# Rework of the output tail: second-half RMS factor, scaling order, and the split of the final residual adds and stores across engines

A Trainium2 kernel in raw Bass, reviewed for correctness before it was run.

## The reference

~~~python
import jax, jax.numpy as jnp
from jax import lax
import numpy as np
D_MODEL = 2048
BATCH = 1
SEQ = 512
DEPTH = 1
GRID_W = 64
CTX_LEN = 256
D_MIX = D_MODEL
D_FOURIER = D_MIX // 2
N_FOURIER_GROUPS = 4
FOURIER_GROUP = D_FOURIER // N_FOURIER_GROUPS
D_LRU = D_MIX - D_FOURIER
N_LRU_HEADS = 8
LRU_HEAD = D_LRU // N_LRU_HEADS
LRU_CONV = 4
LRU_C = 8.0
D_FF = 5632
FFN_CONV = 3
N_MOD = 6
EPS = 1e-6
POS_BASE = 10000.0
kernel_name = "hybrid_fourier_rglru_dit_block"
def rms_norm(x, g):
    xf = x.astype(jnp.float32)
    y = xf * lax.rsqrt(jnp.mean(xf * xf, axis=-1, keepdims=True) + EPS)
    return (y * g.astype(jnp.float32)).astype(x.dtype)
def depthwise_conv(x, w, b, left):
    k_w = w.shape[0]
    n = x.shape[1]
    xp = jnp.pad(x, ((0, 0), (left, k_w - 1 - left), (0, 0)))
    y = b
    for k in range(k_w):
        y = y + xp[:, k:k + n] * w[k]
    return y
def grid_pos_embed(n_tokens, dtype):
    rows = n_tokens // GRID_W
    row = jnp.repeat(jnp.arange(rows, dtype=jnp.float32), GRID_W)
    col = jnp.tile(jnp.arange(GRID_W, dtype=jnp.float32), rows)
    quarter = D_MODEL // 4
    freqs = POS_BASE ** (-jnp.arange(quarter, dtype=jnp.float32) / quarter)
    def enc(p):
        ang = p[:, None] * freqs[None, :]
        return jnp.concatenate([jnp.sin(ang), jnp.cos(ang)], axis=-1)
    return jnp.concatenate([enc(row), enc(col)], axis=-1).astype(dtype)
def modulation(cond, w_ada, b_ada):
    m = jax.nn.silu(cond) @ w_ada + b_ada
    return [t[:, None, :] for t in jnp.split(m, N_MOD, axis=-1)]
def modulate(h, shift, scale):
    return h * (1 + scale) + shift
def mixer_inputs(h, w_in, conv_w, conv_b):
    proj = h @ w_in
    u_f, u_x, u_g = jnp.split(proj, [D_FOURIER, D_FOURIER + D_LRU], axis=-1)
    x_c = depthwise_conv(u_x, conv_w, conv_b, LRU_CONV // 2)
    return u_f, x_c, u_g
def lru_coeffs(x_c, w_a, b_a, w_x, b_x, lam):
    bsz, n, _ = x_c.shape
    xh = x_c.reshape(bsz, n, N_LRU_HEADS, LRU_HEAD)
    r = jax.nn.sigmoid((jnp.einsum('blhi,hij->blhj', xh, w_a).reshape(bsz, n, D_LRU) + b_a).astype(jnp.float32))
    i = jax.nn.sigmoid((jnp.einsum('blhi,hij->blhj', xh, w_x).reshape(bsz, n, D_LRU) + b_x).astype(jnp.float32))
    log_a = LRU_C * r * jax.nn.log_sigmoid(lam.astype(jnp.float32))
    a = jnp.exp(log_a)
    inp = jnp.sqrt(-jnp.expm1(2.0 * log_a)) * i * x_c.astype(jnp.float32)
    return a, inp
def linear_scan(a, b, h0, reverse):
    if h0 is not None:
        if reverse:
            b = b.at[:, -1].add(a[:, -1] * h0)
        else:
            b = b.at[:, 0].add(a[:, 0] * h0)
    def combine(e1, e2):
        a1, b1 = e1
        a2, b2 = e2
        return a1 * a2, a2 * b1 + b2
    _, h = lax.associative_scan(combine, (a, b), reverse=reverse, axis=1)
    return h
def bi_rglru(x_c, w_a, b_a, w_x, b_x, lam, h0_fwd, h0_bwd):
    a_f, i_f = lru_coeffs(x_c, w_a[0], b_a[0], w_x[0], b_x[0], lam[0])
    h_f = linear_scan(a_f, i_f, h0_fwd, reverse=False)
    a_b, i_b = lru_coeffs(x_c, w_a[1], b_a[1], w_x[1], b_x[1], lam[1])
    h_b = linear_scan(a_b, i_b, h0_bwd, reverse=True)
    return h_f, h_b
def fourier_mix(u_f, w_f, b_f):
    bsz, n, _ = u_f.shape
    ug = u_f.reshape(bsz, n, N_FOURIER_GROUPS, FOURIER_GROUP).astype(jnp.float32)
    f = jnp.fft.fft2(ug, axes=(1, 3), norm="ortho").real.astype(u_f.dtype)
    y = jnp.einsum('blgc,gcd->blgd', f, w_f).reshape(bsz, n, D_FOURIER)
    return y + b_f
def mixer_output(u_f, h_f, h_b, u_g, w_f, b_f, w_out):
    y_fourier = fourier_mix(u_f, w_f, b_f)
    y_lru = (h_f + h_b).astype(u_g.dtype) * jax.nn.gelu(u_g, approximate=True)
    return jnp.concatenate([y_fourier, y_lru], axis=-1) @ w_out
def conv_ffn(h, w_up, conv_w, conv_b, w_down):
    up = depthwise_conv(h @ w_up, conv_w, conv_b, FFN_CONV // 2)
    g, v = jnp.split(up, 2, axis=-1)
    return (jax.nn.gelu(g, approximate=True) * v) @ w_down
def setup_inputs(seed: int = 0) -> dict:
    key = jax.random.key(seed)
    ks = jax.random.split(key, 32)
    f32 = jnp.float32
    nrm = lambda k, shape, s: jax.random.normal(k, shape, f32) * s
    u = jax.random.uniform(ks[16], (DEPTH, 2, D_LRU), f32, 0.9, 0.999)
    a_base = u ** (1.0 / LRU_C)
    lam = jnp.log(a_base) - jnp.log1p(-a_base)
    return {
        "x": nrm(ks[0], (BATCH, SEQ, D_MODEL), 1.0),
        "c": nrm(ks[1], (BATCH, D_MODEL), 1.0),
        "ctx": nrm(ks[2], (BATCH, CTX_LEN, D_MODEL), 1.0),
        "c_ctx": nrm(ks[3], (D_MODEL,), 1.0),
        "w_ada": nrm(ks[4], (DEPTH, D_MODEL, N_MOD * D_MODEL), 0.5 * D_MODEL ** -0.5),
        "b_ada": nrm(ks[5], (DEPTH, N_MOD * D_MODEL), 0.01),
        "g_mix_pre": 1.0 + nrm(ks[6], (DEPTH, D_MODEL), 0.02),
        "g_mix_post": 1.0 + nrm(ks[7], (DEPTH, D_MODEL), 0.02),
        "g_ffn_pre": 1.0 + nrm(ks[8], (DEPTH, D_MODEL), 0.02),
        "g_ffn_post": 1.0 + nrm(ks[9], (DEPTH, D_MODEL), 0.02),
        "w_in": nrm(ks[10], (DEPTH, D_MODEL, D_FOURIER + 2 * D_LRU), D_MODEL ** -0.5),
        "conv_lru_w": nrm(ks[11], (DEPTH, LRU_CONV, D_LRU), LRU_CONV ** -0.5),
        "conv_lru_b": nrm(ks[12], (DEPTH, D_LRU), 0.01),
        "w_rec_gate": nrm(ks[13], (DEPTH, 2, N_LRU_HEADS, LRU_HEAD, LRU_HEAD), LRU_HEAD ** -0.5),
        "b_rec_gate": nrm(ks[14], (DEPTH, 2, D_LRU), 0.01),
        "w_in_gate": nrm(ks[15], (DEPTH, 2, N_LRU_HEADS, LRU_HEAD, LRU_HEAD), LRU_HEAD ** -0.5),
        "b_in_gate": nrm(ks[17], (DEPTH, 2, D_LRU), 0.01),
        "lru_lambda": lam,
        "w_fourier": nrm(ks[18], (DEPTH, N_FOURIER_GROUPS, FOURIER_GROUP, FOURIER_GROUP), FOURIER_GROUP ** -0.5),
        "b_fourier": nrm(ks[19], (DEPTH, D_FOURIER), 0.01),
        "w_out": nrm(ks[20], (DEPTH, D_MIX, D_MODEL), D_MIX ** -0.5),
        "w_up": nrm(ks[21], (DEPTH, D_MODEL, 2 * D_FF), D_MODEL ** -0.5),
        "conv_ffn_w": nrm(ks[22], (DEPTH, FFN_CONV, 2 * D_FF), FFN_CONV ** -0.5),
        "conv_ffn_b": nrm(ks[23], (DEPTH, 2 * D_FF), 0.01),
        "w_down": nrm(ks[24], (DEPTH, D_FF, D_MODEL), D_FF ** -0.5),
    }
def reference(x, c, ctx, c_ctx, w_ada, b_ada, g_mix_pre, g_mix_post, g_ffn_pre, g_ffn_post,
              w_in, conv_lru_w, conv_lru_b, w_rec_gate, b_rec_gate, w_in_gate, b_in_gate,
              lru_lambda, w_fourier, b_fourier, w_out, w_up, conv_ffn_w, conv_ffn_b, w_down):
    n_lat = x.shape[1]
    x = x + grid_pos_embed(n_lat, x.dtype)[None]
    for l in range(DEPTH):
        last = l == DEPTH - 1
        sh1, sc1, gt1, sh2, sc2, gt2 = modulation(c, w_ada[l], b_ada[l])
        csh1, csc1, cgt1, csh2, csc2, cgt2 = modulation(c_ctx[None], w_ada[l], b_ada[l])
        lru_p = (w_rec_gate[l], b_rec_gate[l], w_in_gate[l], b_in_gate[l], lru_lambda[l])
        hc = modulate(rms_norm(ctx, g_mix_pre[l]), csh1, csc1)
        uf_c, xc_c, ug_c = mixer_inputs(hc, w_in[l], conv_lru_w[l], conv_lru_b[l])
        hf_c, hb_c = bi_rglru(xc_c, *lru_p, None, None)
        hx = modulate(rms_norm(x, g_mix_pre[l]), sh1, sc1)
        uf_x, xc_x, ug_x = mixer_inputs(hx, w_in[l], conv_lru_w[l], conv_lru_b[l])
        hf_x, hb_x = bi_rglru(xc_x, *lru_p, hf_c[:, -1], hb_c[:, 0])
        y_x = mixer_output(uf_x, hf_x, hb_x, ug_x, w_fourier[l], b_fourier[l], w_out[l])
        x = x + gt1 * rms_norm(y_x, g_mix_post[l])
        hx2 = modulate(rms_norm(x, g_ffn_pre[l]), sh2, sc2)
        x = x + gt2 * rms_norm(conv_ffn(hx2, w_up[l], conv_ffn_w[l], conv_ffn_b[l], w_down[l]), g_ffn_post[l])
        if not last:
            y_c = mixer_output(uf_c, hf_c, hb_c, ug_c, w_fourier[l], b_fourier[l], w_out[l])
            ctx = ctx + cgt1 * rms_norm(y_c, g_mix_post[l])
            hc2 = modulate(rms_norm(ctx, g_ffn_pre[l]), csh2, csc2)
            ctx = ctx + cgt2 * rms_norm(conv_ffn(hc2, w_up[l], conv_ffn_w[l], conv_ffn_b[l], w_down[l]), g_ffn_post[l])
    return x
_drawn_inputs = setup_inputs
def setup_inputs(seed=0):
    import zlib
    import numpy as np
    out = dict(_drawn_inputs(seed))
    spreads = {}
    factors = {'ctx': 5.817,
     'b_ada': 4.136,
     'g_mix_pre': 7.998,
     'g_mix_post': 8.0,
     'g_ffn_pre': 24.392,
     'g_ffn_post': 31.977,
     'conv_lru_b': 8.0,
     'b_rec_gate': 64.0,
     'b_in_gate': 64.0,
     'b_fourier': 64.0,
     'conv_ffn_b': 49.079}
    for name, (base, spread) in spreads.items():
        noise = np.random.default_rng([zlib.crc32(name.encode()), seed]).standard_normal(out[name].shape)
        drawn = base * np.exp(spread * noise) if base else spread * noise
        out[name] = __import__('jax').numpy.asarray(drawn.astype(out[name].dtype))
    for name, factor in factors.items():
        out[name] = (out[name] * factor).astype(out[name].dtype)
    return out
~~~

## The kernel before

This version passed the check below.

Parts that the change does not touch are left out, as marked.

~~~python
from contextlib import ExitStack
import numpy as np
import concourse.bass as bass
from concourse import mybir
F32 = mybir.dt.float32
F32R = mybir.dt.float32r
ALU = mybir.AluOpType
ACT = mybir.ActivationFunctionType
ds = bass.ds
P = 128
D = 2048
KT = D // P
L = 512
C = 256
GRID = 64
HEADS = 8
GROUPS = 4
GW = 256
FT = 5632 // P
CH = 4
UNIT = 8 * P
NFREQ = L // 2 + 2
EPS = 1e-6
RING = 5
SLOT0 = 8
UX, UG = {0: (0, 7), 1: (0, 7)}, {0: (0, 7), 1: (0, 7)}
# ... lines 27 to 29 left out
UF = [SLOT0 + 4 * 6 + 2 * n for n in range(2 * GROUPS)]
OUT_H = {}
# ... lines 32 to 35 left out
FIRST = 3
FFN0 = OUT_H[KT - 1][1] + 1
UP = {}
# ... lines 39 to 42 left out
DOWN, DOWN_UNITS, DOWN_TILE, TILES_IN, TILES_BY, WIDTH = {}, {}, {}, {}, {}, {}
# ... lines 44 to 65 left out
TILES = _t
LAST_DOWN = _n
for _u in range(KT // 2):
    DOWN_TILE[LAST_DOWN + _u] = TILES + 2 * _u + 2
UNITS = LAST_DOWN + KT // 2
KEPT = 4
H = L // 2
QUADS = ((0, 1), (2, 3), (4, 5), (6, 7))
KICK = 0
SETS = 3
WSUM = {UP[_p] + _w: 4 * (_p - CH) + _w for _p in range(CH, FT) for _w in range(4)}
NSUM = 3 * 2 * P
ASIDE = 16
SLOT, BEFORE, TURN = [], [], []
for _n in range(UNITS):
    SLOT.append(_n % RING)
    BEFORE.append(_n - (4 if R0 <= _n < R0 + 4 and SLOT[-1] < RING - 1 else RING))
    TURN.append(SLOT.count(SLOT[-1]))
LAST = [(_m, 0, L) for _m in range(4)] + [(_m, 0, H) for _m in range(4, KT)] + [(_m, H, L) for _m in range(4, KT)]
SPLIT = KT
SUM_BANK = (4, 0, 1, 2, 3, 6)
BY_PE = 2 * len(SUM_BANK)
COUNT = {}
for _n in range(UNITS):
    COUNT[_n] = _n + 1 - sum(_d <= _n for _d in DOWN_TILE)
AFTER_OUT = {0: (), 1: (), 2: (OUT_H[4][1],), 3: OUT_H[5]}
for _m in range(4, KT):
    AFTER_OUT[_m] = (OUT_H[_m][0] + 4, OUT_H[_m][0] + 5)
AFTER_OUT[KT - 2] = (FFN0, FFN0 + 1)
AFTER_OUT[KT - 1] = (FFN0 + 2,)
NADA = 8
A0UNITS = KT // 2
A0SLOTS = 12
ASLOTS = 3
ACOL = 1024
COLS = (0, 1, 2, 4, 3, 6, 7)
STRIPS = 5
EARLY = 8
STRIPS_AT = {OUT_H[4][1]: (0, 1)}
for _i in range(2, EARLY):
    STRIPS_AT[OUT_H[_i + 5][0]] = (_i,)
FFN_ADA = 5
ADA_RING = []
# ... lines 109 to 114 left out
CROSS_AT = ((), (), (), (), (0, 1), (2, 3), (4, 5), (6, 7), (8,), (9,), (10,), (11,), (12,), (13,), (14,), ())
ADA_SLOT = (4, 4, 4, 4, 0, 4, 4, 4)
ADA_FREE = (0, 1, 2, 0, 3, 5, 6)
SUM_AFTER = {7: 2, 11: 3}
TAKE_AT = {8: 2, 12: 3}
ADA_OUT = (0, 0, 2, 3, 3, 3, 3, 3, 3, 4, 4, 3, 3, 3, 2, 0)
ADA_LOAD = (44, 47, 54, 62, 70)
ADA_PAIRS = range(CH + 2, CH + 2 + 2 * KT)
FFN_SUM = {CH + 2 + KT: 5, CH + 2 + 2 * KT: 6}
PAR = {}
NPAR = 0
# ... lines 126 to 130 left out
LATE = {}
NCONV = NLATE = 0
for _name, _n in (("ffn_conv_w", 3 * 2 * FT), ("ffn_conv_b", 2 * FT), ("row_pos", 8 * (L // GRID)), ("col_pos", 8 * GRID)):
    LATE[_name] = (NLATE, _n)
    NLATE += _n
    if _name == "ffn_conv_b":
        NCONV = NLATE
NPOS = NLATE - NCONV
# ... lines 139 to 146 left out
def build(nc, x1_d, acc_d, x_t, ctx_t, par_d, late_d, stream, ada0, adabg, gates_d, tabs_d, wf_d, out_t):
    ctx = ExitStack()
    with ctx:
        def sem(name):
            return ctx.enter_context(nc.semaphore(name))
        def sbuf(stack, name, shape, dt=F32, side=None):
            return stack.enter_context(nc.sbuf_tensor(name, shape, dt, side=side))
# ... lines 154 to 173 left out
        def lcol(t, name, a=0, n=None, first=0):
            at, width = LATE[name]
            return t[:, ds(at + a - first, width if n is None else n)]
        def tile(t, k, a=0, b=L):
            return t[:, ds(k * L + a, b - a)]
        ones, ident, pick, quarters = pcol("ones"), pcol("ident"), pcol("pick"), pcol("quarters")
# ... lines 180 to 286 left out
        def stage(i):
            return quarters_of[:, 2 * i:2 * i + 2, 1, :]
        def in_stage(tile):
            return tile.rearrange("p (two l) -> p two l", two=2)
        def x1_back(k):
            return (late_raw if k < KT // 2 else x0)[:, KT // 2 + k % 8, :]
        def x1_two(k):
            at = KT // 2 + k % 8
            return (late_raw if k < KT // 2 else x0)[:, at:at + 2, H:L]
        def last_square_home(i):
            _, a0, a1 = LAST[i]
            if i < SPLIT:
# ... lines 299 to 319 left out
        bank = [ctx.enter_context(nc.psum_tensor(f"bank{i}", [P, 512], F32)) for i in range(8)]
# ... lines 321 to 389 left out
        UG_BANK = [1, 6, 1, 1, 1, 1, 1, 1]
        UF_BANK = [0, 1, 3, 2, 4, 0, 1, 3]
        M_BANK, P_BANK, Y_BANK = (6, 7), (5, 2), ((5, 2), (6, 7))
        OUT_BANK = (0, 1, 3, 4)
# ... lines 394 to 402 left out
        def _(sp):
# ... lines 404 to 436 left out
            def load_sums(i):
                sp.dma_start(acc[:, ds(4 * i * L, 4 * L)].rearrange("p (k l) -> p k l", k=4), acc_d[:, 4 * i:4 * i + 4, :]).then_inc(quarter_in[i], 16)
            def load_first_sums():
                sp.wait_ge(*used(UP[FT - 1] + 1))
# ... lines 441 to 459 left out
                    for i in STRIPS_AT[n]:
                        load_strip(i)
                if n == FFN0 + 3:
                    load_late_strips()
                if n - FFN0 in (6, 8, 9, 11):
                    i = (6, 8, 9, 11).index(n - FFN0)
                    sp.wait_ge(h2_pre, 4 * i + 4)
                    sp.dma_start(x1_d[:, 4 * i:4 * i + 4, :], x1[:, 4 * i:4 * i + 4, :]).then_inc(x1_kept, 16)
            sp.wait_ge(x1_kept, 16 * 4)
            for i, half_of in enumerate((late_raw, x0)):
                sp.dma_start(half_of[:, KT // 2:KT, :], x1_d[:, 8 * i:8 * i + 8, :]).then_inc(x1_in_again, 16)
            for k in range(KT):
                sp.wait_ge(out_pool, k + 1)
                sp.dma_start(out_t[:, k, 0:H], x1_back(k)[:, 0:H]).then_inc(stored, 16)
            def store_two(i):
                sp.wait_ge(out_copied, i + 1)
                sp.dma_start(out_t[:, 2 * i:2 * i + 2, H:L], x1_two(2 * i)).then_inc(stored, 16)
            def store_one(k):
                sp.wait_ge(out_ready, k - BY_PE + 1)
                sp.dma_start(out_t[:, k, H:L], x1_back(k)[:, H:L]).then_inc(stored, 16)
            store_two(0)
            store_two(2)
            store_one(12)
            store_one(13)
            store_one(14)
            store_two(4)
            store_one(15)
            sp.wait_ge(stored, 16 * (KT + len(SUM_BANK) + KT - BY_PE))
        @block.gpsimd
        def _(pool):
            def load_ada(first, stop):
                for q in range(first, stop):
                    slot, _, before = ADA_RING[q]
                    if before >= 0:
                        pool.wait_ge(ada_eaten, before + 1)
                    if q == FFN_ADA * KT:
                        pool.wait_ge(ada_eaten, q)
                    pool.dma_start(ada_raw(slot), adabg[COLS[q // KT] * KT + q % KT]).then_inc(ada_in[slot], 16)
            def load_wf(g):
                pool.wait_ge(m_done, g)
                pool.dma_start(wf_raw[:, :, :], wf_d[g]).then_inc(wf_in, 16)
            pool.wait_ge(turned, NADA)
            pool.wait_ge(mod_made, NADA)
            load_ada(0, 19)
            pool.wait_ge(*used(UX[7][1]))
            for n in range(2):
                pool.dma_start(chan_raw[:, n, :], tabs_d[n, :, 0:2 * GW]).then_inc(chan_in, 16)
            pool.dma_start(wf_raw[:, :, :], wf_d[0]).then_inc(wf_in, 16)
            load_ada(19, 31)
            pool.wait_ge(head_done, HEADS)
            for n in range(2):
                pool.dma_start(tok_raw[:, n, :], tabs_d[2 + n]).then_inc(tok_in, 16)
            load_wf(1)
            load_ada(31, 33)
# ... lines 514 to 516 left out
            load_ada(35, 44)
            pool.wait_ge(yc_ready, KT)
            pool.dma_start(late_par[:, :], late_d).then_inc(late_in, 16)
            for i in range(4):
                pool.dma_start(x1[:, 4 * i:4 * i + 4, :], x_t[:, 4 * i:4 * i + 4, :]).then_inc(tile_moved[i], 16)
                load_ada(ADA_LOAD[i], ADA_LOAD[i + 1])
            def add_down(t, m, first):
                pool.wait_ge(down_added, t + 1)
                if first:
                    pool.dma_start(in_stage(acc_d[:, m, :]), stage(t % 4)).then_inc(tile_moved[t % 4], 16)
                else:
                    pool.wait_ge(tile_moved[t % 4], 16 + 16 * (t // 4))
                    pool.dma_start(in_stage(acc_d[:, m, :]), stage(t % 4), accum_op=ALU.add).then_inc(tile_moved[t % 4], 16)
            taken, block = 0, FFN_ADA * KT + 1
            load_ada(ADA_LOAD[4], block)
            for n in range(FIRST, FT):
                for m, blocks in DOWN[n]:
                    add_down(taken, m, blocks[0][0] == 0)
                    taken += 1
                if n in ADA_PAIRS and block < len(COLS) * KT:
                    load_ada(block, block + 1)
                    block += 1
            pool.wait_ge(x1_in_again, 32)
            for k in range(KT):
                pool.wait_ge(tail_scaled, k + 1)
                x = x1_back(k)[:, 0:H]
                nc.gpsimd.tensor_tensor(x, x, tile(acc, k, 0, H), ALU.add).then_inc(out_pool, 1)
        @block.scalar
        def _(act):
            chain = Chain(act, act_chain)
            a = nc.scalar
            def hi(*units):
                for n in units:
                    act.wait_ge(*raw_sem(n))
                    if n in WSUM:
                        act.wait_ge(blocks_summed, sum(u <= n for u in WSUM))
                        a.activation(hi_unit(n), raw_unit(n), ACT.Copy)
                        raw, high, _ = sums_of(n)
                        a.activation(high, raw, ACT.Copy).then_inc(hi_done, 1)
                    else:
                        a.activation(hi_unit(n), raw_unit(n), ACT.Copy).then_inc(hi_done, 1)
            def square(dst, src, n, fewer=0):
                if n > 1:
                    act.wait_ge(sq_added, n - 1 + fewer)
                a.activation(dst, src, ACT.Square).then_inc(sq_done, 1)
            def std(b, rms):
                a.activation(rms, b[:, 0:rms.shape[-1]], ACT.Sqrt, bias=eps[:, :], scale=1.0 / D).then_inc(std_done, 1)
            act.wait_ge(par_in, 16)
            a.activation(csil[:, :], pcol("cond"), ACT.Sigmoid).then_inc(csig_done, 1)
            chain.step(a.activation(decay[:, 0, :], pcol("lam"), ACT.Abs))
            chain.wait()
            a.activation(decay[:, 1, :], decay[:, 0, :], ACT.Exp, scale=-1.0).then_inc(exp_lam, 1)
            act.wait_ge(csil_done, 2)
            a.activation(tot[:, 20:24], pcol("ones", 0, 4), ACT.Sqrt)
            for k in range(KT):
# ... lines 572 to 574 left out
                elif k >= 6:
                    act.wait_ge(sq_added, k - 5)
                a.activation(sq_home(k), x0[:, k, :], ACT.Square).then_inc(sq_done, 1)
            def square_c(k):
                if k % 8 == 0:
# ... lines 580 to 610 left out
            def gelu(h):
                if h < 2:
                    act.wait_ge(first_ug, h + 1)
                else:
                    act.wait_ge(*used(UG[h][1]))
                a.activation(tile(y_lru, h), bank[UG_BANK[h]][:, :], ACT.Gelu_apprx_tanh).then_inc(gelu_done, 1)
            def seeds(h):
                taps, bias = pcol("lru_conv_w", h * 4 + 2, 1), pcol("lru_conv_b", h, 1)
# ... lines 619 to 621 left out
                bx, bc = ux_bank(h)
                a.activation(xc[:, h % 2, C:C + L], bx[:, :], ACT.Identity, bias=bias, scale=taps).then_inc(xc_seed, 1)
                a.activation(xc[:, h % 2, 0:C], bc[:, 0:C], ACT.Identity, bias=bias, scale=taps).then_inc(xc_seed, 1)
            def sigmoids(h, d):
                act.wait_ge(gates_done, 2 * h + d + 1)
# ... lines 627 to 636 left out
            def exps(h):
# ... lines 638 to 645 left out
                for d in range(2):
                    a.activation(lru_r[:, d, :], lru_r[:, d, :], ACT.Exp,
                                 scale=decay[:, 2, 2 * h + d:2 * h + d + 1]).then_inc(exp_done, 1)
            def roots(h):
                for d in range(2):
                    act.wait_ge(gap_done, 2 * h + d + 1)
                    a.activation(lru_u[:, d, :], lru_u[:, d, :], ACT.Sqrt).then_inc(root_done, 1)
            def copy_uf(n):
                act.wait_ge(*used(UF[n] + 1))
                a.activation(tile(y_four, n), bank[UF_BANK[n]][:, :], ACT.Copy).then_inc(uf_copied, 1)
            def round_wf(g):
                act.wait_ge(wf_in, 16 * g + 16)
# ... lines 658 to 772 left out
            def out_tile(m):
                act.wait_ge(*used(OUT_H[m][1]))
                b = bank[OUT_BANK[m % 4]]
                if m == KT - 1:
                    a.activation(tile(acc, m), b[:, :], ACT.Copy).then_inc(y_copied, 1)
                square(sq1[:, 0, :], b[:, :], KT + 2 * m)
                if m > 0:
                    act.wait_ge(sq_added, KT + 2 * m)
                a.activation(sq1[:, 1, :], b[:, :], ACT.Square, scale=gain_y[:, m:m + 1]).then_inc(sq_done, 1)
                if m < KT - 1:
                    a.activation(tile(acc, m), b[:, :], ACT.Copy).then_inc(y_copied, 1)
            act.wait_ge(yc_ready, KT)
            act.wait_ge(z_scale, 1)
# ... lines 786 to 788 left out
            act.wait_ge(sums_y, 1)
            a.activation(tot[:, 4:8], bank[7][:, 0:4], ACT.Sqrt, bias=eps[:, :], scale=1.0 / D).then_inc(std_done, 1)
            act.wait_ge(x1_total, 1)
            a.activation(tot[:, 12:16], tot[:, 8:12], ACT.Sqrt, bias=eps[:, :], scale=1.0 / D).then_inc(std_done, 1)
            act.wait_ge(late_in, 16)
            for k in range(KT):
                shift = mod_x[:, 3 * KT + k:3 * KT + k + 1]
                act.wait_ge(h2_pre, k + 1)
                a.activation(h_hi[:, k, :], tile(acc, k), ACT.Identity, bias=shift).then_inc(h2_rounded, 1)
                hi(*AFTER_H2.get(k, ()))
                if k == 3:
                    act.wait_ge(strip_used, KT)
                    a.activation(ada_acc1[:, 0:2 * P], bank[2][:, 0:2 * P], ACT.Copy).then_inc(strip_copied, 1)
            def seed(src, dst, at, done):
                a.activation(dst, src, ACT.Identity, bias=lcol(late_par, "ffn_conv_b", at, 1),
                             scale=lcol(late_par, "ffn_conv_w", at * 3 + 1, 1)).then_inc(done, 1)
            def round_act(q):
                a.activation(act_hi[:, q, :], cg[:, q % 2, :], ACT.Copy).then_inc(ffn_round, 1)
            def round_t(half):
                q0 = 4 * half
                act.wait_ge(t_made, half + 1)
                if half == 0:
                    act.wait_ge(x1_kept, 16 * 4)
# ... lines 812 to 835 left out
            def gelu_of(n):
                act.wait_ge(conv_g, n + 1)
                a.activation(cg[:, n % 2, :], cg[:, n % 2, :], ACT.Gelu_apprx_tanh).then_inc(ffn_gelu, 1)
            def round_first(half):
                q0 = 4 * half
                act.wait_ge(*used(UP[FIRST] + 1 + 2 * half))
                a.activation(first_of_two(h_hi[:, 2 * q0:2 * q0 + 8, :]), quarters_of[:, q0:q0 + 4, 1, :], ACT.Copy).then_inc(t_rounded, 1)
            def copy_first(n):
# ... lines 844 to 883 left out
            hi(UP[CH] + 2)
            take_down(FIRST, 9, 10, 11)
            for n in range(CH, FT):
                u = UP[n]
                seeds_of(n - 1)
                hi(u + 3)
                gelu_of(n - 1)
                hi(u + 4, u + 5)
                round_of(n - 1)
                hi(u + 6)
                copy_first(n)
                for unit in DOWN_UNITS[n]:
                    tiles = TILES_IN[unit]
                    take_down(n, *tiles[:len(tiles) // 2])
                    hi(unit + 3)
                    take_down(n, *tiles[len(tiles) // 2:])
            def tail_root(half):
                act.wait_ge(totals, half + 1)
                rms, b = (cv[:, H:L], bank[5][:, 0:H]) if half else (tot[:, 0:2], bank[4][:, 0:2])
                a.activation(rms, b, ACT.Sqrt, bias=eps[:, :], scale=1.0 / D).then_inc(std_done, 1)
            seeds_of(FT - 1)
            gelu_of(FT - 1)
            act.wait_ge(ffn_prod, FT)
            round_act(CH - 1)
            hi(LAST_DOWN + 3)
            act.wait_ge(ffn_split, FT)
            hi(LAST_DOWN + 4, LAST_DOWN + 5)
            for i, (m, a0, a1) in enumerate(LAST):
                act.wait_ge(down_added, TILES + i + 1)
                if i < SPLIT:
                    square(last_square_home(i), tile(acc, m, a0, a1), i + 3 * KT, -2)
                else:
                    act.wait_ge(sq_added, 3 * KT + (13, 14, 15, 15, 16, 17)[(i - SPLIT) // 2])
                    a.activation(last_square_home(i), tile(acc, m, a0, a1), ACT.Square).then_inc(sq_done, 1)
                if i in (3, 5):
                    hi(LAST_DOWN + 6 + (i - 3) // 2)
                if i == SPLIT:
# ... lines 921 to 929 left out
        def _(pe):
# ... lines 931 to 938 left out
            for k in range(6):
                pe.wait_ge(sq_done, k + 1)
                t.matmul(bank[0][:, :], ones, sq_home(k), start=k == 0, stop=False).then_inc(sq_added, 1)
            for i in range(5):
                pe.wait_ge(sq_paired, i + 1)
                t.matmul(bank[0][:, :], ones, sq_home(7 + 2 * i), start=False, stop=i == 4).then_inc(sq_added, 2)
            def ada_unit(u):
                i, slot = u % A0UNITS, u % A0SLOTS
# ... lines 947 to 963 left out
            def add_c(k):
                pe.wait_ge(csq_done, k + 1)
                t.matmul(bank[1][:, 0:C], ones, csq_home(k), start=k == 0, stop=k == KT - 1).then_inc(csq_added, 1)
            for k in range(8):
                add_c(k)
# ... lines 969 to 1018 left out
            inputs_of_two(KT - 1)
            def half(out, n, which):
                pe.wait_ge(lo_done, n + 1)
                for j in range(8):
# ... lines 1023 to 1206 left out
            for m in range(4, KT):
                pe.wait_ge(sq_done, KT + 2 * (m - 4) + 2)
                pe.wait_ge(y_copied, m - 3)
                for which in range(2):
# ... lines 1211 to 1213 left out
                if m in SUM_AFTER:
                    sum_ada(SUM_AFTER[m], bank[5])
            def token_sums(ss, b, start, stop):
                for j in range(4):
                    mm = t.matmul(b[:, j:j + 1], ss[:, P * j:P * j + P], ones[:, 0:1], start=start and j == 0, stop=stop and j == 3)
                return mm
            def spread_tokens(diag, b):
                t.matmul(b[:, :], ones, diag, start=True, stop=True).then_inc(spread, 1)
            last = KT + 2 * KT
            pe.wait_ge(sq_added, last - 2)
            token_sums(ss1, bank[7], True, False)
            pe.wait_ge(y_copied, KT - 1)
            token_sums(ss_z, bank[1], True, False)
            pe.wait_ge(sq_done, last - 1)
            token_sums(sq1[:, 0, :], bank[7], False, True).then_inc(sums_y, 1)
            pe.wait_ge(sq_done, last)
            token_sums(sq1[:, 1, :], bank[1], False, True).then_inc(sums_z, 1)
            pe.wait_ge(xz_added, KT)
            token_sums(ss_xz, bank[6], True, True).then_inc(sums_xz, 1)
            pe.wait_ge(ada_read, FFN_ADA - 1)
            pe.wait_ge(diag_made, 1)
            spread_tokens(ss1[:, :], bank[5])
            pe.wait_ge(diag_made, 2)
            spread_tokens(ss_z[:, :], bank[6])
            def first_pairs(kg, pairs, which=range(4)):
# ... lines 1239 to 1337 left out
                else:
                    pe.wait_ge(sum_v, n - CH)
                down(n, TILES_BY[n - 1], 4)
            def last_down(i, ks):
                m, a0, a1 = LAST[i]
                for k in ks:
                    mm = three(bank[LAST_BANK(i)][:, 0:a1 - a0], *block_of(LAST_DOWN + m // 2, CH * (m % 2) + k), act_hi[:, k, a0:a1],
                               act_lo[:, k, a0:a1], k == 0, k == CH - 1)
                if k == CH - 1:
                    mm.then_inc(down_done, 1)
            def tail_totals():
                pe.wait_ge(sq_added, 3 * KT - 2 + SPLIT)
                for j in range(2):
                    mm = t.matmul(bank[4][:, j:j + 1], ss2[:, ds(P * j, P)], ones[:, 0:1], start=True, stop=True)
                mm.then_inc(totals, 1)
            def tail_spread():
                pe.wait_ge(diag_made, 3)
                t.matmul(bank[6][:, 0:H], ones, cv[:, 0:H], start=True, stop=True).then_inc(spread, 1)
            def tail_last_totals():
                pe.wait_ge(sq_added, 3 * KT + 18)
                t.matmul(bank[5][:, 0:H], ones, ss2[:, H:L], start=True, stop=False)
                t.matmul(bank[5][:, 0:H], ones, ss_last[:, 0:H], start=False, stop=False)
                t.matmul(bank[5][:, 0:H], ones, ss_last[:, H:L], start=False, stop=False)
                pe.wait_ge(sq_done, 3 * KT + len(LAST) - 1)
                t.matmul(bank[5][:, 0:H], ones, last_square_home(len(LAST) - 2), start=False, stop=False)
                pe.wait_ge(sq_done, 3 * KT + len(LAST))
                t.matmul(bank[5][:, 0:H], ones, last_square_home(len(LAST) - 1), start=False, stop=True).then_inc(totals, 1)
            def residual_first(i):
                b = SUM_BANK[i]
                pe.wait_ge(x1_in_again, 32)
                if b == 4:
                    pe.wait_ge(std_done, 5)
                elif b == 6:
                    pe.wait_ge(tail_scaled, KT)
                else:
                    pe.wait_ge(down_added, TILES + KT + 8 + b + 1)
                t.matmul(bank[b][:, :], ident, x1_two(2 * i), start=True, stop=False)
            def add_scaled():
                for i, b in enumerate(SUM_BANK):
                    for j in range(2):
                        k = 2 * i + j
                        pe.wait_ge(tail_scaled, KT + k + 1)
                        mm = t.matmul(bank[b][:, ds(H * j, H)], ident, tile(acc, k, H, L), start=False, stop=j == 1)
                    mm.then_inc(x1_summed, 1)
            pe.wait_ge(ffn_split, FT - 1)
            pe.wait_ge(sum_v, FT - 1 - CH)
            for i in range(4):
                pe.wait_ge(lo_done, LAST_DOWN + i // 2 + 1)
                last_down(i, range(CH - 1))
            pe.wait_ge(sum_v, FT - CH)
            for i in range(4, 6):
                pe.wait_ge(lo_done, LAST_DOWN + i // 2 + 1)
                last_down(i, range(CH - 1))
            pe.wait_ge(ffn_split, FT)
            for i in range(6):
                last_down(i, (CH - 1,))
            for i in range(6, len(LAST)):
                if i < KT:
                    pe.wait_ge(lo_done, LAST_DOWN + i // 2 + 1)
                pe.wait_ge(down_added, TILES + i - 3)
                last_down(i, range(CH))
                if i == SPLIT:
                    tail_totals()
                if i == SPLIT + 2:
                    tail_spread()
            residual_first(0)
            tail_last_totals()
            for i in range(1, len(SUM_BANK)):
                residual_first(i)
            add_scaled()
        @block.vector
        def _(dve):
            chain = Chain(dve, dve_chain)
            v = nc.vector
            def lo(*units):
                for n in units:
                    dve.wait_ge(hi_done, n + 1)
                    if n in WSUM:
                        v.tensor_tensor(lo_unit(n), raw_unit(n), hi_unit(n).bitcast(F32), ALU.subtract)
                        raw, high, low = sums_of(n)
                        v.tensor_tensor(low, raw, high.bitcast(F32), ALU.subtract).then_inc(lo_done, 1)
                    else:
                        v.tensor_tensor(lo_unit(n), raw_unit(n), hi_unit(n).bitcast(F32), ALU.subtract).then_inc(lo_done, 1)
            def add_square(ss, sq, n, first=False, fewer=0):
                dve.wait_ge(sq_done, n + 1)
                if first:
                    v.tensor_copy(ss, sq).then_inc(sq_added, 1)
                else:
                    dve.wait_ge(sq_added, n + fewer)
                    v.tensor_tensor(ss, ss, sq, ALU.add).then_inc(sq_added, 1)
            def inverse_rms(n, rms):
                dve.wait_ge(std_done, n + 1)
                v.reciprocal(rms, rms).then_inc(rms_done, 1)
                dve.wait_ge(rms_done, n + 1)
            eaten = 0
            def eat_ada(blocks):
                nonlocal eaten
                for _i in range(blocks):
# ... lines 1436 to 1440 left out
                    if k == 0:
                        if ADA_FREE[n]:
                            dve.wait_ge(ada_summed, ADA_FREE[n])
                        v.tensor_scalar(dst, ada_raw(s), scale, None, ALU.mult).then_inc(ada_eaten, 1)
                    else:
                        dve.wait_ge(ada_eaten, q)
                        v.scalar_tensor_tensor(dst, ada_raw(s), scale, dst, ALU.mult, ALU.add).then_inc(ada_eaten, 1)
                    eaten += 1
            def take_ada(n, b, col=0):
# ... lines 1450 to 1462 left out
            for k in range(7, KT, 2):
                dve.wait_ge(sq_done, k + 1)
                v.tensor_tensor(sq_home(k), sq_home(k), sq_home(k - 1), ALU.add).then_inc(sq_paired, 1)
            inverse_rms(0, ss_x[:, :])
            dve.wait_ge(totals0, 1)
            v.tensor_copy(tot[:, 0:4], bank[3][:, 0:4]).then_inc(x_kept, 1)
            lo(0)
            inverse_rms(1, ss_c[:, :])
# ... lines 1471 to 1547 left out
            def finish_head(h):
# ... lines 1549 to 1565 left out
                dve.wait_ge(gelu_done, h + 1)
                v.tensor_tensor(tile(y_lru, h), tile(y_lru, h), lru_u[:, 0, C:C + L], ALU.mult).then_inc(head_done, 1)
            def split_chan():
                dve.wait_ge(chan_hi_done, 1)
# ... lines 1570 to 1613 left out
            def fourier_output(g):
# ... lines 1615 to 1617 left out
                for dt in range(2):
# ... lines 1619 to 1628 left out
                    chain.step(v.tensor_copy(tile(y_four, n, C, C + 1), cosine[:, C:C + 1]))
                    v.tensor_tensor(tile(y_four, n, C + 1, L), cosine[:, C - 1:0:-1], b[:, C - 1:0:-1], ALU.add).then_inc(yf_read, 1)
                dve.wait_ge(yf_read, 2 * g + 2)
                clear_odd()
# ... lines 1633 to 1766 left out
            def diagonal(dst, col):
                for j in range(4):
                    ins = v.tensor_scalar(dst[:, P * j:P * j + P], ident, tot[:, col + j:col + j + 1], None, ALU.mult)
                ins.then_inc(diag_made, 1)
            lo(FFN0 + 2)
            inverse_rms(2, tot[:, 4:8])
# ... lines 1773 to 1781 left out
            chain.wait()
            v.tensor_tensor(q, q, tot[:, 0:4], ALU.add).then_inc(x1_total, 1)
            def residual(k):
                chain.step(v.scalar_tensor_tensor(tile(acc, k), tile(acc, k), gain_y[:, k:k + 1], bank[5][:, :], ALU.mult, ALU.mult))
# ... lines 1786 to 1788 left out
            diagonal(ss_z, 12)
            dve.wait_ge(spread, 1)
            residual(0)
            dve.wait_ge(spread, 2)
            def take_strips():
                at = 2 * KT + 8 * STRIPS
# ... lines 1795 to 1828 left out
            chain.wait()
            def make_t(half):
                q0 = 4 * half
                for q in range(q0, q0 + 4):
# ... lines 1833 to 1843 left out
                ins.then_inc(t_made, 1)
            def split_t(half):
                q0 = 4 * half
                dve.wait_ge(t_rounded, half + 1)
                if half == 0:
                    v.tensor_tensor(kick_lo[:, :], kick_raw[:, :], kick_hi[:, :].bitcast(F32), ALU.subtract)
# ... lines 1850 to 1852 left out
                ins.then_inc(t_ready, 1)
            def split_first(half):
                q0 = 4 * half
                dve.wait_ge(t_rounded, half + 3)
                v.tensor_tensor(first_of_two(h_lo[:, 2 * q0:2 * q0 + 8, :]), quarters_of[:, q0:q0 + 4, 1, :],
                                first_of_two(h_hi[:, 2 * q0:2 * q0 + 8, :]).bitcast(F32), ALU.subtract).then_inc(t_ready, 1)
# ... lines 1859 to 1866 left out
            def multiply(n):
                dve.wait_ge(conv_v, n + 1)
                dve.wait_ge(ffn_gelu, n + 1)
                v.tensor_tensor(cg[:, n % 2, :], cg[:, n % 2, :], cv[:, :], ALU.mult).then_inc(ffn_prod, 1)
            def sum_blocks(n):
                dve.wait_ge(*raw_sem(n))
# ... lines 1873 to 1971 left out
            split_act(FT - 1, CH - 1)
            lo(LAST_DOWN + 3)
            chain.step(v.tensor_tensor(gain_d, mod_x[:, 5 * KT:6 * KT], pcol("g_ffn_post"), ALU.mult))
            def add_last(i):
                m, a0, a1 = LAST[i]
                dve.wait_ge(down_done, TILES + i + 1)
                dve.wait_ge(quarter_in[m // 4], 32)
                v.tensor_tensor(tile(acc, m, a0, a1), tile(acc, m, a0, a1), bank[LAST_BANK(i)][:, 0:a1 - a0], ALU.add).then_inc(down_added, 1)
            def last_square(i):
                _, a0, a1 = LAST[i]
                add_square(ss2[:, a0:a1], last_square_home(i), i + 3 * KT, first=(i == 0), fewer=-2)
            def last_squares(pair):
                dve.wait_ge(sq_done, 3 * KT + SPLIT + 2 * pair + 2)
                if pair == 1:
                    v.tensor_tensor(ss_last, cg[:, 0, :], cg[:, 1, :], ALU.add).then_inc(sq_added, 1)
                else:
                    dve.wait_ge(sq_added, 3 * KT + 13 + pair)
                    v.tensor_tensor(ss_last, ss_last, cg[:, pair % 2, :], ALU.add).then_inc(sq_added, 1)
            def tail_factor():
                inverse_rms(4, tot[:, 0:2])
                for j in range(2):
                    ins = v.tensor_scalar(cv[:, ds(P * j, P)], ident, tot[:, j:j + 1], None, ALU.mult)
                ins.then_inc(diag_made, 1)
            def scale(half, ks):
                at = half * H
                if not half:
                    dve.wait_ge(spread, 3)
                factor = cv[:, H:L] if half else bank[6][:, 0:H]
                for k in ks:
                    piece = tile(acc, k, at, at + H)
                    v.scalar_tensor_tensor(piece, piece, gain_d[:, k:k + 1], factor, ALU.mult, ALU.mult).then_inc(tail_scaled, 1)
            for i in range(len(LAST)):
                if i == SPLIT:
                    last_square(i - 1)
                add_last(i)
                if 0 < i < SPLIT:
                    last_square(i - 1)
                if i in (SPLIT + 4, SPLIT + 6, SPLIT + 8, SPLIT + 10):
                    last_squares((i - SPLIT) // 2 - 1)
                if i in (3, 5, 7, 9):
                    lo(LAST_DOWN + 4 + (i - 3) // 2)
                if i == SPLIT + 1:
                    tail_factor()
                    chain.wait()
                if SPLIT + 3 <= i < SPLIT + 8:
                    j = 2 * (i - SPLIT - 3)
                    scale(0, (j, j + 1))
            scale(0, range(10, KT))
            inverse_rms(5, cv[:, H:L])
            dve.wait_ge(x1_in_again, 32)
            scale(1, range(BY_PE))
            for k in range(BY_PE, KT):
                scale(1, (k,))
                dve.wait_ge(tail_scaled, KT + k + 1)
                x = x1_back(k)[:, H:L]
                v.tensor_tensor(x, x, tile(acc, k, H, L), ALU.add).then_inc(out_ready, 1)
def dft_tables():
    j, c = np.arange(GW)[:, None], np.arange(GW)[None, :]
    turn = 2 * np.pi * ((j * c) % GW) / GW
    scale = 1 / np.sqrt(L * GW)
    n, k = np.arange(L // 2)[:, None], np.arange(NFREQ)[None, :]
    turn_tok = 2 * np.pi * ((n * k) % L) / L
    sines = np.sin(turn_tok)
    sines[(2 * n * k) % L == 0] = 0.0
    out = np.zeros((4, P, 2 * NFREQ), np.float32)
    for t, table in enumerate((np.cos(turn) * scale, np.sin(turn) * scale, np.cos(turn_tok), sines)):
        width = 2 * table.shape[1]
        out[t, :, :width] = table.reshape(2, P, -1).transpose(1, 0, 2).reshape(P, width)
    return out
def position_tables():
    quarter = D // 4
    freqs = np.float32(10000.0) ** (-np.arange(quarter, dtype=np.float32) / np.float32(quarter))
# ... lines 2044 to 2052 left out
def kernel(**inputs):
# ... lines 2054 to 2123 left out
    args = [nc.dram_tensor(n, val.shape, F32, kind="ExternalInput").ap() for n, val in arrays.items()]
    out = nc.dram_tensor("out_t", (P, KT, L), F32, kind="ExternalOutput").ap()
    kept = nc.dram_tensor("x1_kept_d", (P, KT, L), F32, kind="Internal").ap()
    summed = nc.dram_tensor("down_summed_d", (P, KT, L), F32, kind="Internal").ap()
# ... lines 2128 to 2132 left out
~~~

## The change

The change shortens the end of the kernel. The second-half RMS factor is now computed the way the first half's is: sums per token in two PSUM columns, a small square root and reciprocal, a diagonal, and one matmul that spreads the factor. The second-half residual adds are divided three ways, with PE and ScalarE taking tiles 0–9, VectorE 10–11 and GpSimd 12–15. A new scaling order, `SCALED`, interleaves the GpSimd tiles with the PE pairs so that both can start early, and the stores are reordered to match.

~~~diff
--- before.py
+++ after.py
@@ -82,10 +82,12 @@
     BEFORE.append(_n - (4 if R0 <= _n < R0 + 4 and SLOT[-1] < RING - 1 else RING))
     TURN.append(SLOT.count(SLOT[-1]))
 LAST = [(_m, 0, L) for _m in range(4)] + [(_m, 0, H) for _m in range(4, KT)] + [(_m, H, L) for _m in range(4, KT)]
 SPLIT = KT
-SUM_BANK = (4, 0, 1, 2, 3, 6)
+SUM_BANK = (4, 0, 1, 2, 3)
 BY_PE = 2 * len(SUM_BANK)
+BY_POOL = (12, 13, 14, 15)
+SCALED = (0, 1, 12, 2, 3, 13, 4, 5, 14, 6, 7, 15, 8, 9, 10, 11)
 COUNT = {}
 for _n in range(UNITS):
     COUNT[_n] = _n + 1 - sum(_d <= _n for _d in DOWN_TILE)
 AFTER_OUT = {0: (), 1: (), 2: (OUT_H[4][1],), 3: OUT_H[5]}
@@ -474,17 +476,22 @@
             def store_two(i):
                 sp.wait_ge(out_copied, i + 1)
                 sp.dma_start(out_t[:, 2 * i:2 * i + 2, H:L], x1_two(2 * i)).then_inc(stored, 16)
             def store_one(k):
-                sp.wait_ge(out_ready, k - BY_PE + 1)
+                if k in BY_POOL:
+                    sp.wait_ge(out_pool, KT + BY_POOL.index(k) + 1)
+                else:
+                    sp.wait_ge(out_ready, k - BY_PE + 1)
                 sp.dma_start(out_t[:, k, H:L], x1_back(k)[:, H:L]).then_inc(stored, 16)
-            store_two(0)
-            store_two(2)
             store_one(12)
             store_one(13)
+            store_two(0)
             store_one(14)
+            store_one(15)
+            store_two(2)
+            store_one(10)
+            store_one(11)
             store_two(4)
-            store_one(15)
             sp.wait_ge(stored, 16 * (KT + len(SUM_BANK) + KT - BY_PE))
         @block.gpsimd
         def _(pool):
             def load_ada(first, stop):
@@ -540,8 +547,12 @@
             for k in range(KT):
                 pool.wait_ge(tail_scaled, k + 1)
                 x = x1_back(k)[:, 0:H]
                 nc.gpsimd.tensor_tensor(x, x, tile(acc, k, 0, H), ALU.add).then_inc(out_pool, 1)
+            for k in BY_POOL:
+                pool.wait_ge(tail_scaled, KT + SCALED.index(k) + 1)
+                x = x1_back(k)[:, H:L]
+                nc.gpsimd.tensor_tensor(x, x, tile(acc, k, H, L), ALU.add).then_inc(out_pool, 1)
         @block.scalar
         def _(act):
             chain = Chain(act, act_chain)
             a = nc.scalar
@@ -898,9 +909,9 @@
                     hi(unit + 3)
                     take_down(n, *tiles[len(tiles) // 2:])
             def tail_root(half):
                 act.wait_ge(totals, half + 1)
-                rms, b = (cv[:, H:L], bank[5][:, 0:H]) if half else (tot[:, 0:2], bank[4][:, 0:2])
+                rms, b = tot[:, 2 * half:2 * half + 2], bank[7 if half else 4][:, 0:2]
                 a.activation(rms, b, ACT.Sqrt, bias=eps[:, :], scale=1.0 / D).then_inc(std_done, 1)
             seeds_of(FT - 1)
             gelu_of(FT - 1)
             act.wait_ge(ffn_prod, FT)
@@ -1352,32 +1363,37 @@
                 mm.then_inc(totals, 1)
             def tail_spread():
                 pe.wait_ge(diag_made, 3)
                 t.matmul(bank[6][:, 0:H], ones, cv[:, 0:H], start=True, stop=True).then_inc(spread, 1)
+            def token_sums2(ss, start, stop):
+                for j in range(2):
+                    mm = t.matmul(bank[7][:, j:j + 1], ss[:, ds(P * j, P)], ones[:, 0:1], start=start and j == 0, stop=stop and j == 1)
+                return mm
             def tail_last_totals():
+                pe.wait_ge(sq_done, 3 * KT + len(LAST) - 1)
+                token_sums2(last_square_home(len(LAST) - 2), True, False)
                 pe.wait_ge(sq_added, 3 * KT + 18)
-                t.matmul(bank[5][:, 0:H], ones, ss2[:, H:L], start=True, stop=False)
-                t.matmul(bank[5][:, 0:H], ones, ss_last[:, 0:H], start=False, stop=False)
-                t.matmul(bank[5][:, 0:H], ones, ss_last[:, H:L], start=False, stop=False)
-                pe.wait_ge(sq_done, 3 * KT + len(LAST) - 1)
-                t.matmul(bank[5][:, 0:H], ones, last_square_home(len(LAST) - 2), start=False, stop=False)
+                token_sums2(ss2[:, H:L], False, False)
+                token_sums2(ss_last[:, 0:H], False, False)
+                token_sums2(ss_last[:, H:L], False, False)
                 pe.wait_ge(sq_done, 3 * KT + len(LAST))
-                t.matmul(bank[5][:, 0:H], ones, last_square_home(len(LAST) - 1), start=False, stop=True).then_inc(totals, 1)
+                token_sums2(last_square_home(len(LAST) - 1), False, True).then_inc(totals, 1)
+            def last_spread():
+                pe.wait_ge(diag_made, 4)
+                t.matmul(bank[5][:, 0:H], ones, cv[:, H:L], start=True, stop=True).then_inc(spread, 1)
             def residual_first(i):
                 b = SUM_BANK[i]
                 pe.wait_ge(x1_in_again, 32)
                 if b == 4:
                     pe.wait_ge(std_done, 5)
-                elif b == 6:
-                    pe.wait_ge(tail_scaled, KT)
                 else:
                     pe.wait_ge(down_added, TILES + KT + 8 + b + 1)
                 t.matmul(bank[b][:, :], ident, x1_two(2 * i), start=True, stop=False)
             def add_scaled():
                 for i, b in enumerate(SUM_BANK):
                     for j in range(2):
                         k = 2 * i + j
-                        pe.wait_ge(tail_scaled, KT + k + 1)
+                        pe.wait_ge(tail_scaled, KT + SCALED.index(k) + 1)
                         mm = t.matmul(bank[b][:, ds(H * j, H)], ident, tile(acc, k, H, L), start=False, stop=j == 1)
                     mm.then_inc(x1_summed, 1)
             pe.wait_ge(ffn_split, FT - 1)
             pe.wait_ge(sum_v, FT - 1 - CH)
@@ -1399,10 +1415,11 @@
                 if i == SPLIT:
                     tail_totals()
                 if i == SPLIT + 2:
                     tail_spread()
+            tail_last_totals()
             residual_first(0)
-            tail_last_totals()
+            last_spread()
             for i in range(1, len(SUM_BANK)):
                 residual_first(i)
             add_scaled()
         @block.vector
@@ -1986,18 +2003,17 @@
                     v.tensor_tensor(ss_last, cg[:, 0, :], cg[:, 1, :], ALU.add).then_inc(sq_added, 1)
                 else:
                     dve.wait_ge(sq_added, 3 * KT + 13 + pair)
                     v.tensor_tensor(ss_last, ss_last, cg[:, pair % 2, :], ALU.add).then_inc(sq_added, 1)
-            def tail_factor():
-                inverse_rms(4, tot[:, 0:2])
-                for j in range(2):
+            def tail_factor(half):
+                inverse_rms(4 + half, tot[:, 2 * half:2 * half + 2])
+                for j in range(2 * half, 2 * half + 2):
                     ins = v.tensor_scalar(cv[:, ds(P * j, P)], ident, tot[:, j:j + 1], None, ALU.mult)
                 ins.then_inc(diag_made, 1)
             def scale(half, ks):
                 at = half * H
-                if not half:
-                    dve.wait_ge(spread, 3)
-                factor = cv[:, H:L] if half else bank[6][:, 0:H]
+                dve.wait_ge(spread, 3 + half)
+                factor = bank[5 if half else 6][:, 0:H]
                 for k in ks:
                     piece = tile(acc, k, at, at + H)
                     v.scalar_tensor_tensor(piece, piece, gain_d[:, k:k + 1], factor, ALU.mult, ALU.mult).then_inc(tail_scaled, 1)
             for i in range(len(LAST)):
@@ -2010,20 +2026,20 @@
                     last_squares((i - SPLIT) // 2 - 1)
                 if i in (3, 5, 7, 9):
                     lo(LAST_DOWN + 4 + (i - 3) // 2)
                 if i == SPLIT + 1:
-                    tail_factor()
+                    tail_factor(0)
                     chain.wait()
                 if SPLIT + 3 <= i < SPLIT + 8:
                     j = 2 * (i - SPLIT - 3)
                     scale(0, (j, j + 1))
-            scale(0, range(10, KT))
-            inverse_rms(5, cv[:, H:L])
+            scale(0, range(10, 12))
+            tail_factor(1)
+            scale(0, range(12, KT))
             dve.wait_ge(x1_in_again, 32)
-            scale(1, range(BY_PE))
-            for k in range(BY_PE, KT):
-                scale(1, (k,))
-                dve.wait_ge(tail_scaled, KT + k + 1)
+            scale(1, SCALED)
+            for k in range(BY_PE, BY_POOL[0]):
+                dve.wait_ge(tail_scaled, KT + SCALED.index(k) + 1)
                 x = x1_back(k)[:, H:L]
                 v.tensor_tensor(x, x, tile(acc, k, H, L), ALU.add).then_inc(out_ready, 1)
 def dft_tables():
     j, c = np.arange(GW)[:, None], np.arange(GW)[None, :]
~~~

## The check

The check is the build for the chip, then a run in the instruction-level simulator with its race detector on. The run must end, and the outputs must be finite and agree with the reference within bounds. The ways it can end:

A. it passes
B. a data race: two accesses to the same memory (SBUF, PSUM or DRAM) that nothing orders, a PSUM bank conflict among them
C. a semaphore race: a wait that different increments can meet, or an increment or clear that is not ordered with a wait and can change what the wait sees
D. deadlock or hang: instructions wait on each other for ever, whether the build finds the cycle, the simulator stops, or the run times out
E. NaN or inf turns up in an output or on the way
F. wrong values: finite, but they differ from the reference by more than the check allows
G. a read of memory that was never written or still holds another tile's data, or an access out of bounds
H. the build refuses the kernel: no space, an operand or instruction that the hardware rules do not allow, or a check of the builder such as low-precision accumulation
I. the chip stops the program with an error

## The review, before the run

**Semaphore counts.**
- `tail_scaled`: the first half gives 10 in the loop (i = 19..23), 2 from `scale(0, range(10, 12))` and 4 from `scale(0, range(12, KT))`. That is 16, in order 0..15, as GpSimd's `tail_scaled, k + 1` expects. The second half runs in `SCALED` order, a permutation of 0..15, and every consumer waits `KT + SCALED.index(k) + 1`. GpSimd's positions are 2, 5, 8, 11 and PE's are 0, 1, 3, 4, 6, 7, 9, 10, 12, 13, so both rise.
- `spread`: two earlier, then `tail_spread` = 3 and `last_spread` = 4. This matches `spread, 3 + half`.
- `diag_made`: two earlier, then 3 and 4.
- `std_done` and `rms_done` reach 5 and 6 through `inverse_rms(4 + half, ...)`.
- `out_pool`: 16 plus 4. Stores wait `KT + BY_POOL.index(k) + 1`. `out_ready` reaches 2 for tiles 10 and 11.
- `stored`: 16 first halves, 5 pairs and 6 singles make 27, equal to `KT + len(SUM_BANK) + KT - BY_PE`. SP stores only pairs 0, 2 and 4. The odd pairs must come from hidden ScalarE code, which held 1, 3, 5 before and should hold 1, 3 now if it iterates over `SUM_BANK`.

**Deadlock.** `tail_last_totals` waits only on `sq_done` and `sq_added`. ScalarE's squares 26 and 27 need `sq_added` 3·KT+17, which VectorE reaches inside its loop. VectorE then blocks in `tail_factor(1)` on `std_done` 6, which needs `totals` 2. PE issues that before `residual_first(0)` and before its own wait on `diag_made` 4. `residual_first(0)` needs `std_done` 5 and a reload that does not depend on the tail. No cycle.

**Bank 7.** It now holds the second-half totals. The last squares' banks end as 0..3 (`TILES + KT + 8 + b + 1`), so they do not overlap it. Any earlier reader of bank 7 precedes ScalarE's square 26, which itself waits for `down_added` from VectorE. PE's first write waits `sq_done, 3 * KT + len(LAST) - 1`, so the order is transitive. Only `j == 0` of the first call has start. Per the Trainium skill's "PSUM — Partial Sum Buffer", that clears the written bits of the whole bank on the quadrants written, so column 1 is overwritten and later calls add. `token_sums` already uses this idiom. ScalarE reads after `totals`, which the last matmul raises.

**Banks 5 and 6.** Bank 5 is written once by `last_spread` and read by VectorE after `spread` 4. Bank 6 keeps the first-half factor and is no longer reused for a residual pair, so deleting the `b == 6` wait is right. While VectorE reads bank 6 for tiles 12–15, PE writes banks 4 and 5, then 0–3.

**Buffers.**
- `tot[:, 2:4]` was last read for `x1_total`, which ScalarE has already waited on.
- `cv[:, H:L]` is written by VectorE after `std_done` 6 and read by PE after `diag_made` 4. PE's earlier read was of `cv[:, 0:H]`.
- GpSimd writes `x1_back(k)[:, H:L]` for 12–15 after `x1_in_again`. PE reads only tiles 0–9 there and VectorE only 10–11.
- Scaling `acc` in columns H:L follows all squares through totals and `std_done`.

**Layout and numerics.** `token_sums2` column j covers tokens H + 128j, lands in `tot[:, 2 + j]`, then in `cv` column H + 128j, then in bank 5 column 128j. That lines up with `tile(acc, k, H, L)`. The sums contain `ss2[:, H:L]`, both halves of `ss_last` and the last two squares, the same terms as before. Each slice is 128 columns of fp32 against `ones[:, 0:1]`, a form `tail_totals` already builds. `scale` has one SBUF and one PSUM tensor input, as before for the first half.

**Least trusted place.** The hidden ScalarE copy loop. A fixed count of six there would wait for a sixth `x1_summed` that never comes. The tuple `SUM_BANK` and the unchanged odd/even store split make a generic loop far more likely.

Chances: A 92%, B 2%, C 1%, D 2%, E 0.5%, F 1%, G 0.5%, H 1%, I 0%.

Forecast: A

## The result

The version passed the check. It also gave the right result on a Trainium2 chip.

## Why

The version passed and gave the right result on the chip. No run with a part left out is shown, so the account below comes from the printed lines, and every slip named is "not run".

**Second-half sums in bank 7.** Column `j` takes five terms: one of the last two squares, `ss2[:, H:L]`, the two halves of `ss_last`, and the other last square. Only the first matmul starts the group: `start=start and j == 0`. The Trainium skill's "PSUM — Partial Sum Buffer" says a starting matmul clears the written bits of the whole bank in the quadrants it writes. Column 1 is therefore overwritten by its first term, and later terms add.

On the chip, by that page, a start on `j == 1` as well would have cleared column 0's bits, so its next term would have replaced the first and the sum would have come out short. `tail_totals` does set `start=True` on both columns, which is harmless there because each column gets one matmul.

**Complete sums before the root.** `LAST` has 4 + 12 + 12 = 28 entries. `last_square(15)` leaves `sq_added` at 3·KT+14, and the calls of `last_squares` for pairs 1 to 4 bring it to 3·KT+18, the value PE waits for. The sixth pair, squares 26 and 27, is summed by PE directly after `sq_done` reaches 3·KT+27 and 3·KT+28. The last matmul raises `totals`, and ScalarE reads bank 7 only after that.

**No cycle between PE, ScalarE and VectorE.** In PE's code the order is `tail_last_totals()`, `residual_first(0)`, `last_spread()`. In VectorE's code `tail_factor(1)` stands after the loop, so the `sq_added` steps PE needs are already issued. VectorE then waits for `std_done` 6, ScalarE for `totals` 2, and PE raises that before it waits for `diag_made` 4.

Had `last_spread()` stood ahead of `tail_last_totals()`, PE would have waited for a diagonal that depends on totals PE had not yet formed. A call of `tail_factor(1)` inside the loop, right before the trip i = 26 that forms pair 4, would have closed a cycle through PE's wait for `sq_done` 3·KT+27.

**The permuted scaling order.** `tail_scaled` reaches 16 in the first half, in tile order. In the second half VectorE follows `SCALED`, and PE, GpSimd and VectorE all wait for `KT + SCALED.index(k) + 1`. Tile 2 is at index 3, so its wait is KT+4. The old form, `KT + k + 1`, gives KT+3, which the scaling of tiles 0, 1 and 12 would satisfy; PE could then have read tile 2 of `acc` before its scaling.

**Reused storage.** `tot[:, 2:4]` was read by VectorE in the add that raises `x1_total`, and ScalarE waited for that semaphore long before. `cv[:, H:L]` goes to PE through `diag_made` 4, and bank 5 goes to VectorE through `spread` 4. Bank 6 keeps the first-half factor because it has left `SUM_BANK`, so delaying tiles 12 to 15 is safe.

**Split of the adds and stores.** PE takes tiles 0–9, VectorE 10–11 and GpSimd 12–15, with no tile shared. `out_pool` runs on from 16 to 20 on one engine in order. The final wait counts 16 + 5 + 6 = 27 stores.

The evidence does not settle which waits have slack, nor whether the tail became faster. The code that copies the pairs and stores the odd ones, taken to be ScalarE's, is left out above, as is `LAST_BANK`; the pass shows only that they agree with the new counts.

## On a chip

The chip run also gave the right result, so here little is left open beyond other timings, which were not run. A simulator pass alone would leave open whether bank 7's written bits behave on silicon as modelled. Two engines meeting in one bank and quadrant, which the Trainium skill's "PSUM — Partial Sum Buffer" says the hardware reports as an error instead of stalling, is among the races that the check already looks for.

## The review in hindsight

The forecast was right. The deciding step was the deadlock trace: "VectorE then blocks in `tail_factor(1)` on `std_done` 6, which needs `totals` 2. PE issues that before `residual_first(0)` and before its own wait on `diag_made` 4." It followed the new three-engine chain in code order and closed the suspicion of a deadlock; the place the review trusted least, the hidden copy loop, could not be read. Checking every consumer against `SCALED.index(k)` closed the next.

One small flaw and one omission remain. "The last squares' banks end as 0..3" names the wrong thing: those banks hold the last down products, and the squares live in SBUF. The `sq_added` total of 3·KT+18 was not worked out; relying on the terms being the same as before was sound, because that wait and the VectorE calls that raise the count are unchanged from a version that passed. Neither affects the forecast.

## What to carry to other kernels

When a producer's order becomes a permutation, every consumer's threshold must be checked against the position in the new order; look for a wait that still counts by tile number. When sums in several columns of one PSUM bank, on the same quadrants, are accumulated in turns over several calls, check that no matmul after the first one there sets start, since it would clear the bits of sums still open. When a step is added to a chain that passes through several engines, write out each engine's waits in code order and check that each increment is issued before its own engine blocks on something later in the chain.
